# A change to a kernel

A Trainium2 kernel in raw Bass. Each change is traced through the code before it is run; then its result is given, and at the end why.

## The inputs

From the reference program:

~~~python
D_MODEL = 1024
BATCH = 1
SEQ = 2048
DEPTH = 1
DEC_BATCH = 1
DEC_SEQ = 64
PAST_LEN = 1024
CHUNK = 64
A_HEADS = 6
A_HEAD_DIM = 64
A_WIDTH = A_HEADS * A_HEAD_DIM
A_PAST_CHUNKS = 8
A_PAST_ROWS = A_PAST_CHUNKS * CHUNK
A_BAND = A_PAST_ROWS + CHUNK
A_REL_MIN = -(CHUNK - 1)
A_REL_MAX = 128
A_REL_SIZE = A_REL_MAX - A_REL_MIN + 1
ATT_SCALE = A_HEAD_DIM ** -0.5
B_HEADS = 6
B_HEAD_DIM = 64
B_WIDTH = B_HEADS * B_HEAD_DIM
B_GROUPS = 2
B_HPG = B_HEADS // B_GROUPS
B_STATE = 128
B_CONV = 4
B_CONV_DIM = B_WIDTH + 2 * B_GROUPS * B_STATE
SSD_CHUNK = 128
C_GROUPS = 4
C_GROUP_DIM = 64
C_WIDTH = C_GROUPS * C_GROUP_DIM
C_CHUNK = 128
D_MIX = A_WIDTH + B_WIDTH + C_WIDTH
IN_SIZES = (A_WIDTH, A_WIDTH, A_WIDTH, B_WIDTH, B_CONV_DIM, B_HEADS, C_WIDTH, C_WIDTH)
N_IN = 3 * A_WIDTH + B_WIDTH + B_CONV_DIM + B_HEADS + 2 * C_WIDTH
D_FF = 2816
FFN_CONV = 3
DN_ALPHA = (2 * DEPTH) ** 0.25
DN_BETA = (8 * DEPTH) ** -0.25
LN_EPS = 1e-5
RMS_EPS = 1e-5
~~~

The reference program's inputs, by name, type and shape:

~~~text
x_prompt: float32 [1, 2048, 1024]
x_sample: float32 [1, 64, 1024]
cache_attn_k: float32 [1, 1, 512, 6, 64]
cache_attn_v: float32 [1, 1, 512, 6, 64]
state_ssm: float32 [1, 1, 6, 64, 128]
state_ssm_conv: float32 [1, 1, 3, 896]
state_ffn_conv: float32 [1, 1, 2, 5632]
ln_in_g: float32 [1024]
ln_in_b: float32 [1024]
w_in: float32 [1, 1024, 2950]
attn_rel_bias: float32 [1, 6, 192]
ssm_conv_w: float32 [1, 4, 896]
ssm_conv_b: float32 [1, 896]
ssm_dt_bias: float32 [1, 6]
ssm_a_log: float32 [1, 6]
ssm_d: float32 [1, 6]
gmlp_w: float32 [1, 4, 128, 128]
gmlp_b: float32 [1, 4, 128]
mix_norm_g: float32 [1, 1024]
w_out: float32 [1, 1024, 1024]
ln1_g: float32 [1, 1024]
ln1_b: float32 [1, 1024]
ffn_w_in: float32 [1, 1024, 5632]
ffn_conv_w: float32 [1, 3, 5632]
ffn_conv_b: float32 [1, 5632]
ffn_w_out: float32 [1, 2816, 1024]
ln2_g: float32 [1, 1024]
ln2_b: float32 [1, 1024]
~~~

## The kernel

This version passes the check below. Parts that the changes do not touch are left out, as marked.

~~~python
import math
from contextlib import ExitStack
import concourse.bass as bass
from concourse import mybir
F32 = mybir.dt.float32
F32R = mybir.dt.float32r
ALU = mybir.AluOpType
ACT = mybir.ActivationFunctionType
P = 128
D = 1024
KD = D // P
SEQ = 2048
NSMP = 64
ROWS = SEQ + NSMP
NT = SEQ // P
CACHE = 512
HEADS = 6
HD = 64
AW = HEADS * HD
STATE = 128
XBC = AW + 4 * STATE
NXBC = XBC // P
CW = 256
CG = 4
DFF = 2816
# ... lines 26 to 29 left out
REL = 192
WIN = CACHE + P
# ... lines 32 to 36 left out
MO_AT = 102272
# ... lines 38 to 45 left out
    eng.nop(nofuse=True)
def tile_rows(t):
    if isinstance(t, int):
        return slice(t * P, t * P + (NSMP if t == NT else P))
    return bass.ds(t * P, P)
def n_rows(t):
    return NSMP if isinstance(t, int) and t == NT else P
# ... lines 53 to 55 left out
    def sb(self, name, shape, dt=F32):
        return self.ctx.enter_context(self.nc.sbuf_tensor(f"{self.stage}_{name}", shape, dt))
    def here(self):
        return -(-self.nc.sbuf_base // 32) * 32
    def over(self, name, at, shape, dt=F32):
        return self.nc.alloc_sbuf_tensor_at(f"{self.stage}_{name}", shape, dt, offset=at)
    def ps(self, name, shape):
        return self.ctx.enter_context(self.nc.psum_tensor(f"{self.stage}_{name}", shape, F32))
    def sem(self, name):
        return self.nc.alloc_semaphore(f"{self.stage}_{name}")
def bc_row(ap1d, n):
    return ap1d.rearrange("(a n) -> a n", a=1).to_broadcast([P, n])
# ... lines 68 to 76 left out
def project_rows(nc, d):
    d["sbuf_base"] = nc.sbuf_base
    d["steps"] = {name: nc.alloc_sbuf_tensor(f"dt_{name}", [P, NT + 1, HEADS], F32)
                  for name in ("dt", "dta", "ncum", "ecum", "dts", "etot")}
    with nc.cleanup_on_exit(), ExitStack() as ctx:
        m = Place(nc, ctx, "pr")
        cols = [(V0, 512), (V0 + 512, 256), (G0, CW), (DT0, HEADS + CW)]
        at = [0, 512, 768, 1024]
        NW = 1024 + HEADS + CW
        raw_at = m.here()
        w_raw = m.sb("w_raw", [P, KD, NW])
# ... lines 88 to 101 left out
        ident = m.sb("ident", [P, P])
# ... lines 103 to 106 left out
        w_loaded = [m.sem(f"w_loaded{k}") for k in range(KD)]
# ... lines 108 to 119 left out
        next_loaded = [m.sem(f"next_loaded{k}") for k in range(4)]
# ... lines 121 to 124 left out
        def tiles(eng, step, then=None, before_last=None, behind_loop=None):
            step(0, 0, 0)
            step(1, 1, 0)
            if then:
                then()
            with eng.Fori(1, 7) as i:
                step(2 * i, 0, i)
                step(2 * i + 1, 1, i)
            if behind_loop:
                behind_loop()
            for t in (14, 15, 16):
                if t == NT and before_last:
                    before_last()
                step(t, t % 2, t // 2)
# ... lines 139 to 162 left out
                    sp.dma_start(d["z_rows"][tile_rows(t), :], z_out[:n, p, :]).then_inc(y_stored[p], 16)
                    sp.dma_start(d["uv_rows"][tile_rows(t), :], uv_out[:n, p, :]).then_inc(y_stored[p], 16)
# ... lines 165 to 194 left out
                def load_next(k):
                    rows = slice(k * P, (k + 1) * P)
                    pool.dma_start(d["pf_w_raw"][:, k, 0:2 * AW], d["w_in"][rows, 0:2 * AW]).then_inc(next_loaded[k], 16)
                    pool.dma_start(d["pf_w_raw"][:, k, 2 * AW:], d["w_in"][rows, X0:X0 + XBC]).then_inc(next_loaded[k], 16)
# ... lines 199 to 362 left out
def project_features(nc, d):
    NC_, steps = NT + 1, d["steps"]
    with nc.cleanup_on_exit(), ExitStack() as ctx:
# ... lines 366 to 371 left out
        W = PFW
        dt, dta, ncum, ecum, dts, etot = (steps[name] for name in ("dt", "dta", "ncum", "ecum", "dts", "etot"))
        raw_at = m.here()
        assert raw_at == d["raw_at"]
        w_raw, w_raw_place = d["pf_w_raw"], m.sb("w_raw_place", [P, 4, W])
        xt, xt_place = d["pf_xt"], m.sb("xt_place", [P, 2, KD, GN])
        dt_bias, a_row = m.sb("dt_bias", [P, HEADS]), m.sb("a_row", [P, HEADS])
        bias = m.over("bias", raw_at, [P, HEADS, WIN])
# ... lines 380 to 385 left out
        d.update(at_q=at_q, at_k=at_k, at_v=at_v)
        ex, w2, num, den = (m.sb(name, [P, NC_, HEADS]) for name in ("ex", "w2", "num", "den"))
        ones, upper = m.sb("ones", [P, P]), m.sb("upper", [P, P])
# ... lines 389 to 395 left out
        NV = 8 * NXBC
        ident, vec_rows, vecs = m.sb("ident", [P, P]), m.sb("vec_rows", [NV, P]), m.sb("vecs", [P, 8, NXBC])
# ... lines 398 to 401 left out
        w_loaded = [m.sem(f"w_loaded{k}") for k in range(4)]
# ... lines 403 to 406 left out
        dt_loaded, const_done = m.sem("dt_loaded"), m.sem("const_done")
        chain_done, exp_done, dta_all_done, cum_done, ncum_done, decay_done = (m.sem("chain_done"), m.sem("exp_done"), m.sem("dta_all_done"),
                                                                              m.sem("cum_done"), m.sem("ncum_done"), m.sem("decay_done"))
# ... lines 410 to 423 left out
        def groups(eng, step, then=None):
# ... lines 425 to 448 left out
        def scale(j):
# ... lines 450 to 737 left out
class Band:
# ... lines 739 to 751 left out
    def key_blocks(self, k, n):
# ... lines 753 to 758 stand in the diff
        bias, bias_place = d["bias"], m.sb("bias_place", [P, HEADS, WIN])
        q, q_place = d["at_q"], m.sb("q_place", [P, 2, HEADS, P])
# ... lines 761 to 766 stand in the diff
        pt = m.sb("pt", [P, 2, 5, P])
# ... lines 768 to 773 stand in the diff
        zero_done, ident_done, ident_r_done = m.sem("zero_done"), m.sem("ident_done"), m.sem("ident_r_done")
        cache_loaded, cache_turned, cache_hi_done, cache_lo_done = (
            m.sem("cache_loaded"), m.sem("cache_turned"), m.sem("cache_hi_done"), m.sem("cache_lo_done"))
        loaded = [m.sem("loaded0"), m.sem("loaded1")]
        smp_loaded = m.sem("smp_loaded")
        s_done, biased, ntop_done, exp_done = m.sem("s_done"), m.sem("biased"), m.sem("ntop_done"), m.sem("exp_done")
# ... lines 780 to 788 stand in the diff
                step(Band(t - 1) if t else None, Band(t), Band(t + 1) if t < NT else None, t % 2)
            for t in range(LOOP0):
                straight(t)
            with eng.Fori(LOOP0 // 2, LOOP1 // 2) as i:
                for p in range(2):
                    t = 2 * i + p
                    step(Band(t - 1), Band(t), Band(t + 1), p)
            if before_last:
                before_last()
            for t in range(LOOP1, NT + 1):
                straight(t)
        def heads(eng, step, before_last=None):
# ... lines 801 to 818 left out
        def col(t):
            return slice(t, t + 1) if isinstance(t, int) else bass.ds(t, 1)
        def keys(e, h, blk, n=P):
            at = 2 * AW * e + h * P
# ... lines 823 to 831 left out
        with nc.Block() as block:
            @block.sync
            def _(sp):
                def load(b, p):
                    load_queries(sp, b, p)
                    if not (isinstance(b.t, int) and b.t <= READY):
                        load_keys(sp, b, p)
                load_keys(sp, Band(READY), READY % 2)
                def step(before, cur, after, p):
                    if after is not None and not (isinstance(after.t, int) and after.t == 1):
                        wait_if(sp, s_done, HEADS * cur.t)
                        alone(sp) if not isinstance(cur.t, int) else None
                        load(after, 1 - p)
# ... lines 845 to 847 left out
                tiles(sp, step, load_cache_v)
# ... lines 849 to 855 stand in the diff
                def move_caches():
# ... lines 857 to 860 left out
                    pool.dma_start(d["prompt_v"], d["v_rows"][SEQ - 512:SEQ, :]).then_inc(caches_stored, 16)
                    pool.dma_start(d["sample_v"], d["v_rows"][SEQ:ROWS, :]).then_inc(caches_stored, 16)
                    pool.dma_start(d["sample_gmlp_v"], d["uv_rows"][SEQ:ROWS, CW:]).then_inc(caches_stored, 16)
                def store_o(b, p):
                    pool.wait_ge(o_done, HEADS * (b.t + 1))
                    alone(pool)
                    pool.dma_start(d["mixed"][tile_rows(b.t), 0:AW], o[:b.nq, p, :]).then_inc(o_stored[p], 16)
                def step(before, cur, after, p):
                    if before is not None:
# ... lines 870 to 880 stand in the diff
                dve.tensor_copy(ident_r[:], ident[:, 0:HD]).then_inc(ident_r_done, 1)
# ... lines 882 to 943 left out
            def _(act):
                def exp(x):
# ... lines 946 to 948 left out
                    act.activation(s[:b.nq, h % 3, :b.width], s[:b.nq, h % 3, :b.width], ACT.Exp,
                                   bias=ntop[:b.nq, h:h + 1],
# ... lines 951 to 970 left out
            def _(pe):
# ... lines 972 to 989 left out
                def turn(x):
# ... lines 991 to 994 left out
                    for k in range(b.nb):
                        w = b.block_rows(k)
                        at = k * P if k < NFIRST else REST + (k - NFIRST) * P
# ... lines 998 to 1041 left out
                for b in range(5):
# ... lines 1043 to 1045 left out
                    for h in range(HEADS):
                        c = slice(h * HD, (h + 1) * HD)
                        pe.matmul(dst[:, c], keys(0, h, blk, n), ident_r[:], start=True, stop=False)
                        last = pe.matmul(dst[:, c], keys(1, h, blk, n), ident_r[:], start=False, stop=True)
# ... lines 1050 to 1058 stand in the diff
        at = MO_AT
        for name, shape, dt in (("w_raw", [P, KD, D], F32), ("w_hi", [P, KD, D], F32R), ("w_lo", [P, KD, D], F32R), ("mt_hi", [P, 2, KD, P], F32R),
                                ("mt_lo", [P, 2, KD, P], F32R), ("mx", [P, 2, D], F32), ("g_mix", [P, D], F32), ("ss", [P, 8], F32),
                                ("rms", [P, 8], F32), ("inv", [P, 8], F32)):
            mo[name] = m.over(f"mo_{name}", at, shape, dt)
            at += 4 * math.prod(shape[1:])
        mo_sq = m.over("mo_sq", MO_AT + 4 * D * (3 * KD - 1), [P, D])
        NC_ = NT + 1
# ... lines 1067 to 1088 stand in the diff
                                                                        m.sem("exp_done"), m.sem("cbm_done"), m.sem("mix_done"))
# ... lines 1090 to 1096 stand in the diff
            for t in range(4):
# ... lines 1098 to 1103 left out
            for t in range(12, NC_):
# ... lines 1105 to 1110 stand in the diff
            return a[:, col(t), :].rearrange("p a h -> p (a h)").unsqueeze(2).to_broadcast([P, HEADS, HD])
        def by_head(a):
            return a.rearrange("p (h c) -> p h c", h=HEADS)
# ... lines 1114 to 1151 stand in the diff
                pool.memset(ones[:], 1.0).then_inc(zero_done, 1)
                pool.wait_ge(zero_done, 2)
                pool.affine_select(out=upper[:], in_=ones[:], compare_op=ALU.is_ge, fill=0.0, base=0,
                                   pattern=[[1, P]], channel_multiplier=-1).then_inc(const_done, 1)
                def scale(t, p):
                    n = n_rows(t)
                    pool.wait_ge(rows_done, t + 1)
# ... lines 1159 to 1163 left out
                    pool.tensor_tensor(by_head(xdt[:n, p, :]), x, per_head(dt, t)[:n], ALU.mult)
# ... lines 1165 to 1194 stand in the diff
                    if not (isinstance(t, int) and t < 2):
# ... lines 1196 to 1211 stand in the diff
                        for s, (c, w) in enumerate(MIX_PARTS):
                            last = act.activation(mo_sq[:, c:c + w], mo["mx"][:, 0, c:c + w], ACT.Square, accum_out=mo["ss"][:, s:s + 1])
                        last.then_inc(mo["sq_done"], 1)
                def take_state(f):
                    act.wait_ge(fin_turned, f + 1)
                    act.copy(st_out[:, f], ps_st[:, 0:AW].rearrange("p (m n) -> p m n", m=3)).then_inc(fin_done, 1)
# ... lines 1218 to 1221 left out
                act.wait_ge(mo["m_turned"], 1)
                act.copy(mo["mt_hi"][:, 0], ps_a[:].rearrange("p (k c) -> p k c", k=KD)).then_inc(mo["m_hi_done"], 1)
# ... lines 1224 to 1251 stand in the diff
                    n = n_rows(t)
                    dve.wait_ge(exp_done, t + 1)
                    dve.wait_ge(cbm_done, t + 1)
                    if not (isinstance(t, int) and t < 2):
                        dve.wait_ge(diag_done, t - 1)
                    for g in range(2):
# ... lines 1258 to 1275 stand in the diff
                    dve.wait_ge(decayed_done, t + 1)
                    dve.tensor_tensor(state[:], decayed[:], ps_st[:, 0:AW], ALU.add).then_inc(state_done, 1)
                    if more:
                        mixing(t + 1, 1 - p)
                    dve.wait_ge(diag_done, t + 1)
# ... lines 1281 to 1294 stand in the diff
                def scale_next(t):
                    if t == NT:
                        dve.wait_ge(mo["sq_done"], 1)
                        dve.tensor_scalar(mo["ss"][:, 0:2], mo["ss"][:, 0:2], 1.0 / AW, EPS, ALU.mult, ALU.add)
                        dve.tensor_scalar(mo["ss"][:, 2:3], mo["ss"][:, 2:3], 1.0 / CW, EPS, ALU.mult, ALU.add).then_inc(mo["ms_done"], 1)
                        for k in range(MO_READY):
                            dve.wait_ge(mo["w_hi_done"], k + 1)
                            dve.tensor_tensor(mo["w_lo"][:, k, :], mo["w_raw"][:, k, :], mo["w_hi"][:, k, :].bitcast(F32),
# ... lines 1303 to 1312 left out
                dve.wait_ge(mo["m_hi_done"], 1)
                dve.tensor_tensor(mo["mt_lo"][:, 0], ps_a[:].rearrange("p (k c) -> p k c", k=KD), mo["mt_hi"][:, 0].bitcast(F32),
                                  ALU.subtract).then_inc(mo["m_lo_done"], 1)
            @block.tensor
# ... lines 1317 to 1343 stand in the diff
                    n = n_rows(t)
# ... lines 1345 to 1350 stand in the diff
                        c = slice(3 * g * HD, 3 * (g + 1) * HD)
# ... lines 1352 to 1362 stand in the diff
                    for h in range(HEADS):
# ... lines 1364 to 1375 stand in the diff
                        for k in range(KD):
                            last = pe.transpose(ps_a[:, k * P:(k + 1) * P], mo["mx"][:, 0, k * P:(k + 1) * P], ident[:])
                        last.then_inc(mo["m_turned"], 1)
# ... lines 1379 to 1392 left out
def mix_out(nc, d):
    names = ("xb_zeroed", "rest_loaded", "t_done", "x_hi_done", "x_lo_done", "s_done", "w_hi_done", "w_lo_done", "smp_stored")
    fu = {name: nc.alloc_semaphore(f"fu_{name}") for name in names}
    fu.update({name: [nc.alloc_semaphore(f"fu_{name}{i}") for i in range(2)] for name in ("xb_loaded", "y_stored", "yt_stored")})
    d["fu"] = fu
    with nc.cleanup_on_exit(), ExitStack() as ctx:
# ... lines 1399 to 1404 left out
        fu.update(at=fu_at, xb=xb, x_hi=x_hi, x_lo0=x_lo0, w=fu_w, w_sum=fu_sum)
# ... lines 1406 to 1408 left out
        mo = d["mo"]
        w_raw, w_hi, w_lo, mt_hi, mt_lo, mx, g_mix = (mo[name] for name in ("w_raw", "w_hi", "w_lo", "mt_hi", "mt_lo", "mx", "g_mix"))
# ... lines 1411 to 1413 left out
        ident = m.sb("ident", [P, P])
# ... lines 1415 to 1422 left out
        w_hi_done, w_lo_done, mx_loaded = mo["w_hi_done"], mo["w_lo_done"], mo["mx_loaded"]
        sq_done, ms_done, rms_done, inv_done, mx_done = (mo[name] for name in ("sq_done", "ms_done", "rms_done", "inv_done", "mx_done"))
        m_turned, m_hi_done, m_lo_done = mo["m_turned"], mo["m_hi_done"], mo["m_lo_done"]
# ... lines 1426 to 1432 left out
        def tiles(eng, step, also=None):
            step(0, 0, 0)
            step(1, 1, 0)
            with eng.Fori(1, 4) as i:
                step(2 * i, 0, i)
                step(2 * i + 1, 1, i)
            for t in range(8, NT + 1):
                if also and t < 14:
                    also(t)
                step(t, t % 2, t // 2)
        X_B11, X_B21, X_T2, X_T1, X_T3, X_B22, X_T4 = range(7)
# ... lines 1444 to 1451 stand in the diff
        def exists(t, ahead):
            return not isinstance(t, int) or t + ahead <= NT
        with nc.Block() as block:
            @block.sync
            def _(sp):
                def load_mx(t, p):
                    n = n_rows(t)
# ... lines 1459 to 1461 left out
                    sp.dma_start(mx[:n, p, :], d["mixed"][tile_rows(t), :]).then_inc(mx_loaded[p], 16)
# ... lines 1463 to 1476 left out
                def load_next(t):
                    if t != 8:
                        return
                    sp.wait_ge(w_lo_done, KD)
                    for half in range(2):
                        cols = slice(half * DFF, half * DFF + P)
                        sp.dma_start(unit_raw[:, half], d["ffn_w_in"][:, cols].rearrange("(k p) c -> p k c", p=P)).then_inc(unit_loaded, 16)
                    for p in range(2):
                        sp.wait_ge(yt_stored[p], 16 * 3)
                    low, high, r = slice(0, KH), slice(KH, KD), FU_ROWS
                    sp.dma_start(xb[:, X_B11, :, FU_H:first_rows], d["x1t"][:, low, 0:r]).then_inc(fu["xb_loaded"][0], 16)
                    sp.dma_start(xb[:, X_B21, :, FU_H:first_rows], d["x1t"][:, high, 0:r]).then_inc(fu["xb_loaded"][1], 16)
                    sp.dma_start(xb[:, X_T1, :, 0:first_rows], d["x1t"][:, low, r - FU_H:2 * r]).then_inc(fu["rest_loaded"], 16)
                    sp.dma_start(xb[:, X_B22, :, 0:first_rows], d["x1t"][:, high, r - FU_H:2 * r]).then_inc(fu["rest_loaded"], 16)
# ... lines 1491 to 1570 left out
            def _(dve):
                def scale(t, p):
# ... lines 1573 to 1711 left out
def ffn_up(nc, d):
    fd = {name: nc.alloc_semaphore(f"fd_{name}") for name in ("w_hi_done", "w_lo_done", "h_hi_done", "h_lo_done", "states_stored")}
    fd.update({name: [nc.alloc_semaphore(f"fd_{name}{i}") for i in range(n)] for name, n in (("w_loaded", 4), ("h_loaded", 4), ("h_stored", 2))})
    d["fd"] = fd
    with nc.cleanup_on_exit(), ExitStack() as ctx:
# ... lines 1717 to 1722 left out
        MT = 2 * KF
        NU = NQ * KF
        LASTP = SEQ - 2 * PW - 354
        GAP = H + LASTP
# ... lines 1727 to 1740 left out
        fd.update(raw=fd_raw, h_raw=fd_h_raw, h_hi=fd_h_hi, h_lo=fd_h_lo, w=fd_w)
        x_hi, x_hi_place = fu["x_hi"], m.sb("x_hi_place", [P, 7, KH, WX])
        part = m.sb("part", [P, 3, WX])
        vecs, ident = m.sb("vecs", [P, 6, MT]), m.sb("ident", [P, P])
# ... lines 1745 to 1750 left out
        w_raw = m.sb("w_raw", [P, 2, 2, KD, P])
# ... lines 1752 to 1758 left out
        ps_a, ps_b, ps_c, ps_v = m.ps("ps_a", [P, 2, 512]), m.ps("ps_b", [P, 2, 512]), m.ps("ps_c", [P, 2, 512]), m.ps("ps_v", [P, 512])
# ... lines 1760 to 1765 left out
        w_loaded = [{i: m.sem(f"w_loaded{p}_{i}") for i in range(W_S2, W_S4 + 1)} for p in range(2)]
# ... lines 1767 to 1911 left out
            def differences(eng, q):
                n = H + width(q)
                b11, b21, b12, b22 = (xb[:, s, :, :n] for s in (X_B11, X_B21, X_T1, X_B22))
                t1, t2, t3, t4 = (xb[:, s, :, :n] for s in (X_T1, X_T2, X_T3, X_T4))
                def t3_step():
                    eng.wait_ge(xb_loaded[0], loaded_x(q)[0])
                    eng.wait_ge(xb_loaded[1], loaded_x(q)[0])
                    eng.wait_ge(rest_loaded, loaded_x(q)[1])
                    eng.wait_ge(xb_zeroed, 2 if q == NQ - 1 else 1)
                    if q:
                        eng.wait_ge(x_lo_done, 7 * q)
                    eng.tensor_tensor(t3, b22, b12, ALU.subtract).then_inc(t_done, 1)
                def t1_step():
                    eng.wait_ge(t_done, 4 * q + 1)
                    eng.tensor_tensor(t1, b12, b11, ALU.subtract).then_inc(t_done, 1)
                def t2_step():
                    eng.wait_ge(t_done, 4 * q + 2)
                    eng.tensor_tensor(t2, b22, t1, ALU.subtract).then_inc(t_done, 1)
                def t4_step():
                    eng.wait_ge(t_done, 4 * q + 3)
                    eng.tensor_tensor(t4, b21, t2, ALU.subtract).then_inc(t_done, 1)
                return t3_step, t1_step, t2_step, t4_step
# ... lines 1934 to 2255 left out
        w_loaded, h_loaded, vec_loaded = fd["w_loaded"], fd["h_loaded"], m.sem("vec_loaded")
# ... lines 2257 to 2263 left out
        def tiles(eng, step):
            step(2, 0, 1)
            step(3, 1, 1)
            with eng.Fori(2, NT // 2) as i:
                step(2 * i, 0, i)
                step(2 * i + 1, 1, i)
            step(NT, 0, NT // 2)
# ... lines 2271 to 2456 left out
OUTPUTS = [
# ... lines 2458 to 2465 left out
SCRATCH = [
# ... lines 2467 to 2488 left out
~~~

## The check

Each version is built for the chip and then run in the instruction-level simulator with its race detector on. The run must end, and the outputs must be finite and agree with the reference within bounds. A version can fail by a data race, a semaphore race, a deadlock, NaN or inf, wrong values, a read of memory that it has not written, or a refusal by the build. The simulator fills memory that was never written with NaN and refuses most reads of bytes that still belong to an earlier tile. The race detector takes semaphore waits and drains, with what follows from them, as order. Queue order serves between TensorE's matmuls and transposes, except in the row-tile case below; on another engine it does not order a compute instruction's write after an earlier compute instruction's read, whatever the distance. It also counts as data races, when nothing orders them, two engines on one PSUM bank and 32-partition quadrant, reads included; two matmuls from different row tiles of one tiling mode into one bank and quadrant; and two Pool instructions in which different Q7 cores both read or both write the same 16 partitions, the cores being counted from each operand's start partition. A wait on an engine's compute instruction covers its earlier compute instructions. Most reads of SBUF or PSUM bytes last written under another tensor's name are refused, padding included.

## Change 1, to the kernel above

~~~diff
--- before.py
+++ after.py
@@ -753,6 +753,9 @@
         at = (k if k < CACHE // P else NT) if self.smp else self.first() + k
         return slice(at, at + n) if isinstance(at, int) else bass.ds(at, n)
 def attention(nc, d):
+    sg = {"o_stored": [nc.alloc_semaphore("at_o_stored0"), nc.alloc_semaphore("at_o_stored1")],
+          "rows_stored": nc.alloc_semaphore("at_rows_stored"), "caches_stored": nc.alloc_semaphore("at_caches_stored")}
+    d["sg"] = sg
     with nc.cleanup_on_exit(), ExitStack() as ctx:
         m = Place(nc, ctx, "at")
         assert m.here() == d["bias_at"]
@@ -761,6 +764,7 @@
         kr, v_all, kv_place = d["at_k"], d["at_v"], m.sb("kv_place", [P, NT + 1, 5 * AW])
         v = v_all[:, :, 4 * AW:]
         q_smp = m.sb("q_smp", [P, HEADS, NSMP], F32R)
+        cache_at = m.here()
         cache = m.sb("cache", [P, 4, HEADS, 2, HD])
         ident, ident_r = m.sb("ident", [P, P]), m.sb("ident_r", [P, HD], F32R)
         s = m.sb("s", [P, 3, WIN])
@@ -768,6 +772,12 @@
         top, ntop, total, inv = (m.sb("top", [P, HEADS]), m.sb("ntop", [P, HEADS]), m.sb("total", [P, HEADS]), m.sb("inv", [P, HEADS]))
         o = m.sb("o", [P, 2, AW])
         k_rows = m.sb("k_rows", [P, 5, AW])
+        for name, shape in (("xbc", [P, 2, NXBC, P]), ("z", [P, 2, AW]), ("uv", [P, 2, 2 * CW])):
+            sg[name] = m.sb(f"sg_{name}", shape)
+        at = cache_at
+        for name, shape in (("ws", [P, CG, P]), ("gb", [P, 8]), ("d_row", [P, 8]), ("st_in", [P, 3, P])):
+            sg[name] = m.over(f"sg_{name}", at, shape)
+            at += 4 * math.prod(shape[1:])
         ps_s, ps_t, ps_o = m.ps("ps_s", [P, 2, 1024]), m.ps("ps_t", [P, 1024]), m.ps("ps_o", [P, 2, 512])
         NFIRST, REST = 3, 512
         NO_REST = HEADS * NFIRST
@@ -780,9 +790,8 @@
         turned, pt_done = m.sem("turned"), m.sem("pt_done")
         rest_turned, rest_done = m.sem("rest_turned"), m.sem("rest_done")
         pv_done, inv_done, o_done = m.sem("pv_done"), m.sem("inv_done"), m.sem("o_done")
-        o_stored = [m.sem("o_stored0"), m.sem("o_stored1")]
-        rows_turned, rows_done, rows_stored = m.sem("rows_turned"), m.sem("rows_done"), m.sem("rows_stored")
-        caches_stored = m.sem("caches_stored")
+        o_stored, rows_stored, caches_stored = sg["o_stored"], sg["rows_stored"], sg["caches_stored"]
+        rows_turned, rows_done, next_loaded = m.sem("rows_turned"), m.sem("rows_done"), m.sem("next_loaded")
         LOOP0, LOOP1 = 6, 14
         def tiles(eng, step, before_last=None):
             def straight(t):
@@ -849,7 +858,6 @@
                 sp.wait_ge(rows_done, 5)
                 sp.dma_start(d["prompt_k"].rearrange("(b p) w -> p b w", p=P), k_rows[:, 0:4, :]).then_inc(rows_stored, 16)
                 sp.dma_start(d["sample_k"], k_rows[:NSMP, 4, :]).then_inc(rows_stored, 16)
-                sp.wait_ge(rows_stored, 32)
             @block.gpsimd
             def _(pool):
                 make_identity(pool, ident, zero_done, ident_done)
@@ -870,11 +878,19 @@
                         store_o(before, 1 - p)
                     if isinstance(cur.t, int) and cur.t == LOOP0 - 1:
                         move_caches()
-                tiles(pool, step)
+                def load_next():
+                    pool.wait_ge(cache_turned, HEADS)
+                    pool.dma_start(sg["d_row"][:, 0:HEADS], bc_row(d["ssm_d"], HEADS)).then_inc(next_loaded, 16)
+                    pool.dma_start(sg["ws"][:], d["gmlp_w"].rearrange("g i j -> i g j")).then_inc(next_loaded, 16)
+                    pool.dma_start(sg["gb"][:, 0:CG], d["gmlp_b"].rearrange("g i -> i g"), allow_slow_non_contiguous=True).then_inc(next_loaded, 16)
+                    pool.dma_start(sg["st_in"][:], d["state_ssm"].rearrange("(m p) n -> p m n", p=P)).then_inc(next_loaded, 16)
+                    for t in range(2):
+                        pool.dma_start(sg["xbc"][:, t], d["xbc_t"][:, :, tile_rows(t)]).then_inc(next_loaded, 16)
+                        pool.dma_start(sg["z"][:, t, :], d["z_rows"][tile_rows(t), :]).then_inc(next_loaded, 16)
+                        pool.dma_start(sg["uv"][:, t, :], d["uv_rows"][tile_rows(t), :]).then_inc(next_loaded, 16)
+                tiles(pool, step, load_next)
                 store_o(Band(NT), 0)
-                pool.wait_ge(o_stored[0], 16 * 9)
-                pool.wait_ge(o_stored[1], 16 * 8)
-                pool.wait_ge(caches_stored, 48)
+                pool.wait_ge(next_loaded, 16 * 10)
             @block.vector
             def _(dve):
                 dve.wait_ge(ident_done, 1)
@@ -1050,9 +1066,9 @@
                     last.then_inc(rows_turned, 1)
 def ssd_and_gmlp(nc, d):
     names = ("w_hi_done", "w_lo_done", "g_mix_loaded", "sq_done", "ms_done", "rms_done", "inv_done", "mx_done",
-             "m_turned", "m_hi_done", "m_lo_done", "fin_stored")
+             "m_turned", "m_hi_done", "m_lo_done", "fin_stored", "w_loaded")
     mo = {name: nc.alloc_semaphore(f"mo_{name}") for name in names}
-    mo.update({name: [nc.alloc_semaphore(f"mo_{name}{i}") for i in range(n)] for name, n in (("w_loaded", KD), ("mx_loaded", 2), ("o_stored", 2))})
+    mo.update({name: [nc.alloc_semaphore(f"mo_{name}{i}") for i in range(n)] for name, n in (("mx_loaded", 2), ("o_stored", 2), ("oc_stored", 2))})
     d["mo"] = mo
     with nc.cleanup_on_exit(), ExitStack() as ctx:
         m = Place(nc, ctx, "sg")
@@ -1067,22 +1083,26 @@
         st_out, ob, oc = m.sb("st_out", [P, 2, 3, P]), m.sb("ob", [P, 2, AW]), m.sb("oc", [P, 2, CW])
         ident, upper, ones = m.sb("ident", [P, P]), m.sb("upper", [P, P]), m.sb("ones", [P, P])
         dt, dta, ncum, ecum, dts, etot = (d["steps"][name] for name in ("dt", "dta", "ncum", "ecum", "dts", "etot"))
-        d_row = m.sb("d_row", [P, HEADS])
-        ws, wt, gb = m.sb("ws", [P, CG, P]), m.sb("wt", [P, CG, P]), m.sb("gb", [P, CG])
-        st_in = m.sb("st_in", [P, 3, P])
+        head = d["sg"]
+        d_row, ws, gb, st_in = (head[name] for name in ("d_row", "ws", "gb", "st_in"))
+        d_row = d_row[:, 0:HEADS]
+        wt = m.sb("wt", [P, CG, P])
         state = m.sb("state", [P, AW])
         decayed = m.sb("decayed", [P, AW])
-        xbc = m.sb("xbc", [P, 4, NXBC, P])
-        z, uv = m.sb("z", [P, 4, AW]), m.sb("uv", [P, 4, 2 * CW])
-        dta_t, ncum_t = m.sb("dta_t", [P, 2, HEADS]), m.sb("ncum_t", [P, 2, HEADS])
+        xbc_slots = m.sb("xbc", [P, 4, NXBC, P])
+        z_slots, uv_slots = m.sb("z", [P, 4, AW]), m.sb("uv", [P, 4, 2 * CW])
+        dta_parts = m.sb("dta_parts", [P, NC_, 2 * HEADS], F32R)
+        dta_t, cum_t = m.sb("dta_t", [P, 2, 2 * HEADS], F32R), m.sb("cum_t", [P, 2, HEADS])
+        upper_r = m.sb("upper_r", [P, P], F32R)
         rows = m.sb("rows", [P, 2, AW + 2 * STATE])
         xdt, xds, xd = m.sb("xdt", [P, 2, AW]), m.sb("xds", [P, 2, AW]), m.sb("xd", [P, 2, AW])
         seg, cbm, mix = m.sb("seg", [P, 2, HEADS, P]), m.sb("cbm", [P, 2, 2, P]), m.sb("mix", [P, 2, HEADS, P])
         y1, y2, y3 = m.sb("y1", [P, AW]), m.sb("y2", [P, AW]), m.sb("y3", [P, AW])
         ps_a, ps_r = m.ps("ps_a", [P, 1024]), m.ps("ps_r", [P, 1024])
         ps_c, ps_off, ps_diag, ps_st = m.ps("ps_c", [P, 512]), m.ps("ps_off", [P, 512]), m.ps("ps_diag", [P, 512]), m.ps("ps_st", [P, 512])
+        dta_hi_done, dta_lo_done, upper_r_done = m.sem("dta_hi_done"), m.sem("dta_lo_done"), m.sem("upper_r_done")
         zero_done, ident_done, const_done = m.sem("zero_done"), m.sem("ident_done"), m.sem("const_done")
-        small_loaded, wt_turned, wt_done = m.sem("small_loaded"), m.sem("wt_turned"), m.sem("wt_done")
+        wt_turned, wt_done = m.sem("wt_turned"), m.sem("wt_done")
         loaded = [m.sem(f"loaded{b}") for b in range(4)]
         dta_done, cum_done, rows_turned, cb_done = m.sem("dta_done"), m.sem("cum_done"), m.sem("rows_turned"), m.sem("cb_done")
         rows_done, seg_done, exp_done, cbm_done, mix_done = (m.sem("rows_done"), m.sem("seg_done"),
@@ -1090,7 +1110,7 @@
         scaled, off_done, st_done, diag_done, gm_done = m.sem("scaled"), m.sem("off_done"), m.sem("st_done"), m.sem("diag_done"), m.sem("gm_done")
         y1_done, y2_done, y3_done, ob_done, oc_done = m.sem("y1_done"), m.sem("y2_done"), m.sem("y3_done"), m.sem("ob_done"), m.sem("oc_done")
         decayed_done, state_done = m.sem("decayed_done"), m.sem("state_done")
-        o_stored, fin_stored = mo["o_stored"], mo["fin_stored"]
+        o_stored, oc_stored, fin_stored = mo["o_stored"], mo["oc_stored"], mo["fin_stored"]
         fin_turned, fin_done, init_turned = m.sem("fin_turned"), m.sem("fin_done"), m.sem("init_turned")
         assert m.here() <= MO_AT
         def chunks(eng, step, also=None):
@@ -1105,6 +1125,12 @@
                 if also:
                     also(t)
                 step(t, t % 4, t % 2, t // 4)
+        def in_place(t):
+            return isinstance(t, int) and t < 2
+        def slot(name, t, b):
+            if in_place(t):
+                return head[name][:, t]
+            return {"xbc": xbc_slots, "z": z_slots, "uv": uv_slots}[name][:, b]
         def col(t):
             return slice(t, t + 1) if isinstance(t, int) else bass.ds(t, 1)
         def per_head(a, t):
@@ -1114,38 +1140,42 @@
         with nc.Block() as block:
             @block.sync
             def _(sp):
-                sp.dma_start(d_row[:], bc_row(d["ssm_d"], HEADS)).then_inc(small_loaded, 16)
-                sp.dma_start(ws[:], d["gmlp_w"].rearrange("g i j -> i g j")).then_inc(small_loaded, 16)
                 def load(t, b):
                     n = n_rows(t)
-                    sp.dma_start(xbc[:, b, :, :n], d["xbc_t"][:, :, tile_rows(t)]).then_inc(loaded[b], 16)
-                    sp.dma_start(z[:n, b, :], d["z_rows"][tile_rows(t), :]).then_inc(loaded[b], 16)
-                    sp.dma_start(uv[:n, b, :], d["uv_rows"][tile_rows(t), :]).then_inc(loaded[b], 16)
-                load(0, 0)
-                sp.dma_start(gb[:], d["gmlp_b"].rearrange("g i -> i g"), allow_slow_non_contiguous=True).then_inc(small_loaded, 16)
-                sp.dma_start(st_in[:], d["state_ssm"].rearrange("(m p) n -> p m n", p=P)).then_inc(small_loaded, 16)
-                for t in range(1, 4):
-                    load(t, t)
+                    sp.dma_start(xbc_slots[:, b, :, :n], d["xbc_t"][:, :, tile_rows(t)]).then_inc(loaded[b], 16)
+                    sp.dma_start(z_slots[:n, b, :], d["z_rows"][tile_rows(t), :]).then_inc(loaded[b], 16)
+                    sp.dma_start(uv_slots[:n, b, :], d["uv_rows"][tile_rows(t), :]).then_inc(loaded[b], 16)
+                for t in range(2, 6):
+                    load(t, t % 4)
                 def step(t, b, p, i):
                     n = n_rows(t)
                     sp.wait_ge(oc_done, t + 1)
                     alone(sp)
-                    sp.dma_start(d["mixed"][tile_rows(t), 2 * AW:], oc[:n, p, :]).then_inc(o_stored[p], 16)
+                    sp.dma_start(d["mixed"][tile_rows(t), 2 * AW:], oc[:n, p, :]).then_inc(oc_stored[p], 16)
                     sp.wait_ge(ob_done, t + 1)
                     alone(sp)
                     sp.dma_start(d["mixed"][tile_rows(t), AW:2 * AW], ob[:n, p, :]).then_inc(o_stored[p], 16)
-                    if not isinstance(t, int) or t + 4 <= NT:
+                    if not isinstance(t, int) or 2 <= t and t + 4 <= NT:
                         load(t + 4, b)
+                    if isinstance(t, int) and t < 4:
+                        sp.dma_start(mo["w_raw"][:, t, :], d["w_out"][t * P:(t + 1) * P, :]).then_inc(mo["w_loaded"], 16)
+                    if not isinstance(t, int) and b % 2 == 0:
+                        k = 2 * i + 2 + b // 2
+                        sp.dma_start(mo["w_raw"][:, bass.ds(k, 1), :], d["w_out"][bass.ds(k * P, P), :].rearrange(
+                            "(a p) c -> p a c", a=1)).then_inc(mo["w_loaded"], 16)
                 def load_next(t):
                     if t == 4:
-                        for k in range(KD):
-                            sp.dma_start(mo["w_raw"][:, k, :], d["w_out"][k * P:(k + 1) * P, :]).then_inc(mo["w_loaded"][k], 16)
                         sp.dma_start(mo["g_mix"][:], bc_row(d["mix_norm_g"], D)).then_inc(mo["g_mix_loaded"], 16)
                     if t == 12:
                         for p in range(2):
-                            sp.wait_ge(o_stored[p], 32)
+                            sp.wait_ge(o_stored[p], 16)
+                            sp.wait_ge(oc_stored[p], 16)
                             sp.dma_start(mo["mx"][:, p, :], d["mixed"][tile_rows(p), :]).then_inc(mo["mx_loaded"][p], 16)
                 chunks(sp, step, load_next)
+                sp.wait_ge(head["o_stored"][0], 16 * 9)
+                sp.wait_ge(head["o_stored"][1], 16 * 8)
+                sp.wait_ge(head["rows_stored"], 32)
+                sp.wait_ge(head["caches_stored"], 48)
             @block.gpsimd
             def _(pool):
                 make_identity(pool, ident, zero_done, ident_done)
@@ -1165,30 +1195,42 @@
                     pool.tensor_tensor(by_head(xds[:n, p, :]), x, per_head(dts, t)[:n], ALU.mult)
                     pool.tensor_tensor(by_head(xd[:n, p, :]), x, d_row[:n, :].unsqueeze(2).to_broadcast([n, HEADS, HD]),
                                        ALU.mult).then_inc(scaled, 1)
-                def back(t, b, p, i):
-                    n = n_rows(t)
+                def decay(t):
                     pool.wait_ge(state_done, NT + 2 if isinstance(t, int) and t == NT else t + 1)
                     pool.tensor_tensor(by_head(decayed[:]), by_head(state[:]), per_head(etot, t), ALU.mult).then_inc(decayed_done, 1)
+                def gate(t, b, p, i):
+                    n = n_rows(t)
+                    pool.wait_ge(y3_done, t + 1)
+                    if not (isinstance(t, int) and t < 2):
+                        pool.wait_ge(o_stored[p], 16 * (2 * i + b // 2))
+                    pool.tensor_tensor(ob[:n, p, :], y3[:n, :], slot("z", t, b)[:n], ALU.mult).then_inc(ob_done, 1)
+                def add_own(t, p):
+                    n = n_rows(t)
                     pool.wait_ge(y1_done, t + 1)
                     wait_if(pool, y3_done, t)
                     pool.tensor_tensor(y2[:n, :], y1[:n, :], xd[:n, p, :], ALU.add).then_inc(y2_done, 1)
-                    pool.wait_ge(y3_done, t + 1)
-                    if not (isinstance(t, int) and t < 2):
-                        pool.wait_ge(o_stored[p], 32 * (2 * i + b // 2))
-                    pool.tensor_tensor(ob[:n, p, :], y3[:n, :], z[:n, b, :], ALU.mult).then_inc(ob_done, 1)
-                pool.wait_ge(small_loaded, 64)
                 scale(0, 0)
                 def step(t, b, p, i):
+                    decay(t)
                     if not isinstance(t, int) or t + 1 <= NT:
                         scale(t + 1, 1 - p)
-                    back(t, b, p, i)
+                    if not (isinstance(t, int) and t == 0):
+                        gate(t - 1, (b - 1) % 4, 1 - p, i if b else i - 1)
+                    add_own(t, p)
                 chunks(pool, step)
+                gate(NT, 0, 0, NT // 4)
                 pool.wait_ge(fin_done, 1)
                 pool.dma_start(d["prompt_ssm"].rearrange("(m p) n -> p m n", p=P), st_out[:, 0]).then_inc(fin_stored, 16)
                 pool.wait_ge(fin_done, 2)
                 pool.dma_start(d["sample_ssm"].rearrange("(m p) n -> p m n", p=P), st_out[:, 1]).then_inc(fin_stored, 16)
             @block.scalar
             def _(act):
+                def take_dta(t, p):
+                    if not (isinstance(t, int) and t < 2):
+                        act.wait_ge(cum_done, t - 1)
+                        act.wait_ge(seg_done, t - 1)
+                    act.activation(cum_t[:, p, :], ncum[:, col(t), :].rearrange("p a h -> p (a h)"), ACT.Copy, scale=-1.0)
+                    act.copy(dta_t[:, p, :], dta_parts[:, col(t), :].rearrange("p a h -> p (a h)")).then_inc(dta_done, 1)
                 def front(t, p):
                     n = n_rows(t)
                     act.wait_ge(rows_turned, t + 1)
@@ -1196,16 +1238,31 @@
                         act.wait_ge(scaled, t - 1)
                         act.wait_ge(st_done, t - 1)
                     act.copy(rows[:n, p, :], ps_r[:n, 0:AW + 2 * STATE]).then_inc(rows_done, 1)
+                    act.wait_ge(cum_done, t + 1)
+                    act.wait_ge(dta_done, t + 1)
+                    if not (isinstance(t, int) and t < 2):
+                        act.wait_ge(mix_done, t - 1)
+                    for h in range(HEADS):
+                        last = act.activation(seg[:n, p, h, :n], ps_a[:n, h * P:h * P + n], ACT.Relu, bias=cum_t[:n, p, h:h + 1], scale=-1.0)
+                    last.then_inc(seg_done, 1)
                     act.wait_ge(seg_done, t + 1)
-                    act.activation(seg[:n, p, :, :n], seg[:n, p, :, :n], ACT.Exp).then_inc(exp_done, 1)
+                    act.activation(seg[:n, p, :, :n], seg[:n, p, :, :n], ACT.Exp, scale=-1.0).then_inc(exp_done, 1)
+                act.copy(dta_parts[:, :, 0:HEADS], dta[:]).then_inc(dta_hi_done, 1)
+                act.wait_ge(dta_lo_done, 1)
+                take_dta(0, 0)
+                take_dta(1, 1)
+                act.wait_ge(const_done, 1)
+                act.copy(upper_r[:], upper[:]).then_inc(upper_r_done, 1)
                 front(0, 0)
                 def step(t, b, p, i):
+                    if not isinstance(t, int) or t + 2 <= NT:
+                        take_dta(t + 2, p)
                     if not isinstance(t, int) or t + 1 <= NT:
                         front(t + 1, 1 - p)
                 def split_next(t):
                     if 12 <= t < NT:
+                        act.wait_ge(mo["w_loaded"], 16 * KD)
                         for k in (2 * (t - 12), 2 * (t - 12) + 1):
-                            act.wait_ge(mo["w_loaded"][k], 16)
                             act.copy(mo["w_hi"][:, k, :], mo["w_raw"][:, k, :]).then_inc(mo["w_hi_done"], 1)
                     if t == NT - 1:
                         act.wait_ge(mo["mx_loaded"][0], 16)
@@ -1224,28 +1281,18 @@
                 take_state(1)
             @block.vector
             def _(dve):
+                dve.wait_ge(dta_hi_done, 1)
+                dve.tensor_tensor(dta_parts[:, :, HEADS:], dta[:], dta_parts[:, :, 0:HEADS].bitcast(F32), ALU.subtract).then_inc(dta_lo_done, 1)
                 dve.memset(state[:], 0.0).then_inc(state_done, 1)
                 def gmlp_weights():
                     dve.wait_ge(wt_turned, 1)
                     dve.tensor_tensor(wt[:], ps_off[:].rearrange("p (g j) -> p g j", g=CG),
                                       upper[:].unsqueeze(1).to_broadcast([P, CG, P]), ALU.mult).then_inc(wt_done, 1)
-                def take_dta(t, p):
-                    if not (isinstance(t, int) and t < 2):
-                        dve.wait_ge(cum_done, t - 1)
-                        dve.wait_ge(seg_done, t - 1)
-                    dve.tensor_copy(ncum_t[:, p, :], ncum[:, col(t), :].rearrange("p a h -> p (a h)"))
-                    dve.tensor_copy(dta_t[:, p, :], dta[:, col(t), :].rearrange("p a h -> p (a h)")).then_inc(dta_done, 1)
-                def differences(t, p):
-                    n = n_rows(t)
-                    dve.wait_ge(cum_done, t + 1)
-                    dve.wait_ge(dta_done, t + 1)
+                def causal(t, p):
+                    n = n_rows(t)
+                    dve.wait_ge(cb_done, t + 1)
                     if not (isinstance(t, int) and t < 2):
                         dve.wait_ge(mix_done, t - 1)
-                    for h in range(HEADS):
-                        last = dve.tensor_scalar(seg[:n, p, h, :n], ps_a[:n, h * P:h * P + n], ncum_t[:n, p, h:h + 1], 0.0,
-                                                 ALU.add, ALU.min)
-                    last.then_inc(seg_done, 1)
-                    dve.wait_ge(cb_done, t + 1)
                     dve.tensor_tensor(cbm[:n, p, :, :n], ps_c[:n, 0:2 * P].rearrange("p (g l) -> p g l", g=2)[:, :, :n],
                                       upper[:n, :n].unsqueeze(1).to_broadcast([n, 2, n]), ALU.mult).then_inc(cbm_done, 1)
                 def mixing(t, p):
@@ -1258,18 +1305,22 @@
                         last = dve.tensor_tensor(mix[:n, p, 3 * g:3 * g + 3, :n], seg[:n, p, 3 * g:3 * g + 3, :n],
                                                  cbm[:n, p, g, :n].unsqueeze(1).to_broadcast([n, 3, n]), ALU.mult)
                     last.then_inc(mix_done, 1)
-                take_dta(0, 0)
-                take_dta(1, 1)
                 gmlp_weights()
-                differences(0, 0)
+                causal(0, 0)
                 mixing(0, 0)
                 def step(t, b, p, i):
                     n = n_rows(t)
                     more = not isinstance(t, int) or t + 1 <= NT
-                    if not isinstance(t, int) or t + 2 <= NT:
-                        take_dta(t + 2, p)
                     if more:
-                        differences(t + 1, 1 - p)
+                        causal(t + 1, 1 - p)
+                    dve.wait_ge(gm_done, t + 1)
+                    if not (isinstance(t, int) and t < 2):
+                        dve.wait_ge(oc_stored[p], 16 * (2 * i + b // 2))
+                    for g in range(CG):
+                        c = slice(g * 64, g * 64 + 64)
+                        last = dve.scalar_tensor_tensor(out=oc[:n, p, c], in0=ps_c[:n, 2 * P + g * 64:2 * P + g * 64 + 64],
+                                                        scalar=gb[:n, g:g + 1], in1=slot("uv", t, b)[:n, c], op0=ALU.add, op1=ALU.mult)
+                    last.then_inc(oc_done, 1)
                     dve.wait_ge(off_done, t + 1)
                     wait_if(dve, y2_done, t)
                     dve.tensor_tensor(by_head(y1[:n, :]), by_head(ps_off[:n, 0:AW]), per_head(ecum, t)[:n], ALU.mult).then_inc(y1_done, 1)
@@ -1281,14 +1332,6 @@
                     dve.wait_ge(y2_done, t + 1)
                     wait_if(dve, ob_done, t)
                     dve.tensor_tensor(y3[:n, :], y2[:n, :], ps_diag[:n, 0:AW], ALU.add).then_inc(y3_done, 1)
-                    dve.wait_ge(gm_done, t + 1)
-                    if not (isinstance(t, int) and t < 2):
-                        dve.wait_ge(o_stored[p], 32 * (2 * i + b // 2))
-                    for g in range(CG):
-                        c = slice(g * 64, g * 64 + 64)
-                        last = dve.scalar_tensor_tensor(out=oc[:n, p, c], in0=ps_c[:n, 2 * P + g * 64:2 * P + g * 64 + 64],
-                                                        scalar=gb[:n, g:g + 1], in1=uv[:n, b, c], op0=ALU.add, op1=ALU.mult)
-                    last.then_inc(oc_done, 1)
                     if isinstance(t, int) and t == NT - 1:
                         dve.wait_ge(init_turned, 1)
                         dve.tensor_copy(state[:], ps_st[:, 0:AW]).then_inc(state_done, 1)
@@ -1317,27 +1360,31 @@
             def _(pe):
                 pe.wait_ge(const_done, 1)
                 pe.wait_ge(ident_done, 1)
-                pe.wait_ge(small_loaded, 64)
                 for g in range(CG):
                     last = pe.transpose(ps_off[:, g * P:(g + 1) * P], ws[:, g, :], ident[:])
                 last.then_inc(wt_turned, 1)
                 def front(t, b, p, i):
                     n = n_rows(t)
-                    pe.wait_ge(loaded[b], 48 * (i + 1))
+                    if not in_place(t):
+                        pe.wait_ge(loaded[b], 48 * (i + 1) - (48 if b < 2 else 0))
+                    xbc = slot("xbc", t, b)
                     wait_if(pe, rows_done, t)
                     for j in range(5):
-                        last = pe.transpose(ps_r[:n, j * P:(j + 1) * P], xbc[:, b, j, :n], ident[:])
+                        last = pe.transpose(ps_r[:n, j * P:(j + 1) * P], xbc[:, j, :n], ident[:])
                     last.then_inc(rows_turned, 1)
                     pe.wait_ge(dta_done, t + 1)
                     wait_if(pe, seg_done, t)
+                    if isinstance(t, int) and t == 0:
+                        pe.wait_ge(upper_r_done, 1)
                     for h in range(HEADS):
-                        last = pe.matmul(ps_a[:n, h * P:h * P + n], dta_t[:n, p, h:h + 1].to_broadcast([n, n]), upper[:n, :n],
-                                         start=True, stop=True)
+                        for e in range(2):
+                            steps = dta_t[:n, p, e * HEADS + h:e * HEADS + h + 1].to_broadcast([n, n])
+                            last = pe.matmul(ps_a[:n, h * P:h * P + n], steps, upper_r[:n, :n], start=e == 0, stop=e == 1)
                     last.then_inc(cum_done, 1)
                     wait_if(pe, cbm_done, t)
                     wait_if(pe, oc_done, t - 1)
                     for g in range(2):
-                        last = pe.matmul(ps_c[:n, g * P:g * P + n], xbc[:, b, 3 + g, :n], xbc[:, b, 5 + g, :n], start=True, stop=True)
+                        last = pe.matmul(ps_c[:n, g * P:g * P + n], xbc[:, 3 + g, :n], xbc[:, 5 + g, :n], start=True, stop=True)
                     last.then_inc(cb_done, 1)
                 front(0, 0, 0, 0)
                 def step(t, b, p, i):
@@ -1345,6 +1392,15 @@
                     more = not isinstance(t, int) or t + 1 <= NT
                     if more:
                         front(t + 1, (b + 1) % 4, 1 - p, i + (b + 1) // 4)
+                    else:
+                        pe.wait_ge(oc_done, t)
+                        pe.wait_ge(cbm_done, t + 1)
+                    if isinstance(t, int) and t == 0:
+                        pe.wait_ge(wt_done, 1)
+                    for g in range(CG):
+                        last = pe.matmul(ps_c[:n, 2 * P + g * 64:2 * P + g * 64 + 64], wt[:n, g, :n],
+                                         slot("uv", t, b)[:n, CW + g * 64:CW + (g + 1) * 64], start=True, stop=True)
+                    last.then_inc(gm_done, 1)
                     pe.wait_ge(scaled, t + 1)
                     pe.wait_ge(state_done, NT + 2 if isinstance(t, int) and t == NT else t + 1)
                     for g in range(2):
@@ -1352,11 +1408,9 @@
                         last = pe.matmul(ps_st[:, c], rows[:n, p, AW + g * P:AW + (g + 1) * P], xds[:n, p, c], start=True, stop=True)
                     last.then_inc(st_done, 1)
                     wait_if(pe, y1_done, t)
-                    if isinstance(t, int) and t == 0:
-                        pe.wait_ge(wt_done, 1)
                     for g in range(2):
                         c = slice(3 * g * HD, 3 * (g + 1) * HD)
-                        last = pe.matmul(ps_off[:n, c], xbc[:, b, 5 + g, :n], state[:, c], start=True, stop=True)
+                        last = pe.matmul(ps_off[:n, c], slot("xbc", t, b)[:, 5 + g, :n], state[:, c], start=True, stop=True)
                     last.then_inc(off_done, 1)
                     pe.wait_ge(mix_done, t + 1)
                     wait_if(pe, y3_done, t)
@@ -1364,12 +1418,6 @@
                         c = slice(h * HD, (h + 1) * HD)
                         last = pe.matmul(ps_diag[:n, c], mix[:n, p, h, :n], xdt[:n, p, c], start=True, stop=True)
                     last.then_inc(diag_done, 1)
-                    if more:
-                        pe.wait_ge(cbm_done, t + 2)
-                    for g in range(CG):
-                        last = pe.matmul(ps_c[:n, 2 * P + g * 64:2 * P + g * 64 + 64], wt[:n, g, :n],
-                                         uv[:n, b, CW + g * 64:CW + (g + 1) * 64], start=True, stop=True)
-                    last.then_inc(gm_done, 1)
                     if isinstance(t, int) and t == NT:
                         pe.wait_ge(mo["mx_done"], 1)
                         pe.wait_ge(seg_done, NC_)
@@ -1444,8 +1492,9 @@
         W_A11, W_A12, W_S2, W_S1, W_S3, W_S4 = range(6)
         first_rows = FU_H + FU_ROWS
         def landed(eng):
-            eng.wait_ge(mo["o_stored"][0], 32 * 9)
-            eng.wait_ge(mo["o_stored"][1], 32 * 8)
+            for stored in (mo["o_stored"], mo["oc_stored"]):
+                eng.wait_ge(stored[0], 16 * 9)
+                eng.wait_ge(stored[1], 16 * 8)
             eng.wait_ge(mo["fin_stored"], 32)
         def early(t):
             return isinstance(t, int) and t < 2
~~~

### Trace

1. The hunks in order.
- Attention header: `o_stored`, `rows_stored` and `caches_stored` move to `sg`, allocated outside the stage.
- Attention buffers: new `sg_xbc`, `sg_z`, `sg_uv`; `ws`, `gb`, `d_row`, `st_in` are laid over `cache` at `cache_at`.
- Attention sp and pool: the closing waits on stores are removed. `load_next` issues ten loads on `next_loaded`, and pool waits 160.
- ssd header: one `w_loaded` semaphore, a new `oc_stored` pair, F32R `dta_parts`, `dta_t`, `upper_r`, and new `cum_t`.
- ssd sp: tiles 0 and 1 are read in place, slots are loaded from tile 2, `w_out` loads are spread over steps, and the store waits move to the end.
- ssd pool: `back` is split into `decay`, `gate` and `add_own`, with `gate` one tile late.
- ssd act: it takes over `take_dta` and the `seg` differences.
- ssd dve: `differences` becomes `causal`, and the `oc` product moves to the front of the step.
- ssd pe: cumulative sums become two F32R matmuls per head. The gmlp matmuls into `ps_c` move from the end of the step to just after `front(t + 1)`.
- mix_out: `landed` waits on both store pairs.

2. Overlay bytes over `cache`. `cache` is 4·6·2·64·4 = 12288 bytes; the overlays take 2048 + 32 + 32 + 1536 = 3648, so they fit. Is `cache` still being read when they land? `pool.wait_ge(cache_turned, HEADS)` precedes the loads. The PE consumers are in left-out lines, and the name and count fit one increment per head.

3. Slot counts. Initial loads are t = 2, 3, 4, 5 into b = 2, 3, 0, 1. For t = 4, b = 0, i = 1 the PE waits 48·2 − 48 = 48, which is the first load of slot 0. For t = 2, b = 2, i = 0 it waits 48. For t = 8, i = 2 it waits 96, the second load of slot 0. Reloads start at t = 2 with tile 6 in slot 2. The last, t = 12, loads tile 16 into slot 0. The counts agree.

4. `w_out` parts. Steps 0 to 3 load k = 0 to 3. In the loop, k = `2 * i + 2 + b // 2` gives 4, 5 for i = 1 and 6, 7 for i = 2. Act waits for all 128 at t = 12, so sharing one semaphore is harmless: only the full count is used.

5. Store counts. `o_stored[p]` and `oc_stored[p]` each rise 16 per tile. For t = 4 (i = 1, b = 0), dve waits `16 * (2 * i + b // 2)` = 32, meaning tiles 0 and 2 on p = 0. In `gate(t - 1, (b - 1) % 4, 1 - p, i if b else i - 1)`, t = 4 gives tile 3, b 3, i 0: 16·(0 + 1) = 16, tile 1 stored. Right. The closing `gate(NT, 0, 0, NT // 4)` waits 16·8 = 128: tiles 0 to 14 on p = 0. Right.

6. Differences on act. The old form is min(ps_a + ncum, 0). The new form is Relu(−ps_a + cum_t) with `cum_t` = −ncum, then Exp at scale −1: exp(−max(−(ps_a + ncum), 0)), the same value. `ps_a` is read by act only after `cum_done`, and PE rewrites it after `wait_if(pe, seg_done, t)`. That bank pair is closed.

7. Now `ps_c`, shape [P, 512] fp32 = 2048 bytes, exactly one bank. Columns 0 to 255 hold the cb products, columns 256 to 511 the gmlp products. The PE writes both; dve reads the first half in `causal` and the second in the `oc` product. Which waits keep PE writes away from dve reads?

8. The removed block was `if more: pe.wait_ge(cbm_done, t + 2)` ahead of the gmlp matmuls. In the new order the PE at step t runs `front(t + 1, ...)`, whose last group ends with `last.then_inc(cb_done, 1)`. It then goes on to `last = pe.matmul(ps_c[:n, 2 * P + g * 64:...` with no wait in the `more` branch, except `wt_done` at t = 0. The `cbm_done` wait stands only in the `else`.

9. First trip, t = 0. `front(1)` waits `cbm_done` ≥ 1 (`wait_if(pe, cbm_done, t)` with t = 1), so `causal(0)` has finished reading. The PE writes cb for tile 1 and raises `cb_done` to 2. Dve, in step 0, enters `causal(1, 1)`: `dve.wait_ge(cb_done, t + 1)` = 2, then reads `ps_c[:n, 0:2 * P]`. Meanwhile the PE passes `wt_done` ≥ 1, raised before `causal(0)`, and issues the four gmlp matmuls into columns 256 to 511 of the same bank, partitions 0 to 127.

10. Does anything else order that read and those writes? The dve read is ordered after the cb matmuls only; `cb_done` is raised before the gmlp matmuls. The PE's next wait on dve work for tile 1 is `mix_done`, later in the step. `dve.wait_ge(gm_done, t + 1)` comes after `causal(t + 1)` in dve's stream and protects only the `oc` read. So nothing orders them in either direction. Disjoint columns do not help: the Trainium skill's PSUM page says a TensorE write and a VectorE read of one bank and quadrant collide even at disjoint columns.

11. Middle trip, t = 6: cb for tile 7 raises `cb_done` to 8, `causal(7)` waits for 8 and reads, and gmlp for tile 6 writes the same bank with no `cbm_done` ≥ 8 wait. The pattern repeats for every t from 0 to 15. At t = 16 the `else` waits `cbm_done` ≥ 17, so the last trip is closed.

12. The moved store waits. `k_rows` is a DMA source in attention, stored by sp, and its stores are now explicitly awaited only at the end of sp's ssd stream. `k_rows` starts 182656 bytes past `bias_at`, inside the span from `MO_AT` that `mo` buffers cover. Act and dve write such buffers near t = 15 and 16 without that semaphore. Exact addresses depend on a base not printed, so a second race is possible there.

13. `gb` sits 155648 bytes past `bias_at`, also in the `mo` span, and is read through t = 16. Whether `w_hi` or the ready part of `w_lo` covers it earlier depends on that base and on `MO_READY`, both unprinted. Any such fault falls at t = 14 or later.

14. Weighing. The `ps_c` conflict between the gmlp matmuls and `causal(t + 1)` is independent of addresses and is met at the first step. Queue order and semaphores give no order there. The forecast is a data race, by PSUM bank conflict, ahead of the later possible faults.

Verdict before the run: it fails with a data race (chance of passing: 4 in 100).

### Result

The version failed with a data race.

~~~text
PsumBankConflict: PSUM bank conflict (core 0): DVE READ(sg_ps_c) and the earlier PE WRITE(sg_ps_c) both use PSUM bank 4, partitions 0-31, and nothing orders them: the earlier instruction is PE instruction #4939 and engine DVE is only synchronized with PE instructions through #4935.
Prior Instruction I-9890 :  PE Matmult out=[dt.float32@sg_ps_c_set+448:[[512, 128], [1, 64]]] in=[dt.float32@at_sg_uv_set+448:[[1024, 128], [1, 64]], dt.float32@sg_wt_set+384:[[512, 128], [1, 128]]] start_tensor_calc=True stop_tensor_calc=True tile_size=(128, 128) tile_position=(0, 0)  update:S[sg_gm_done]++1
Current Instruction I-9483 : DVE TensorTensor wait:S[sg_cb_done]>=2 out=[dt.float32@sg_cbm_set+256:[[512, 128], [1, 256]]] in=[dt.float32@sg_ps_c_set:[[512, 128], [1, 256]], dt.float32@sg_upper_set:[[128, 128], [0, 2], [1, 128]]] op=AluOpType.mult  update:S[sg_cbm_done]++1
~~~

## Trying a fix

Steps 8 to 10 found this fault. PE instruction #4939 is the last tile-0 gmlp matmul, g = 3, writing `sg_ps_c` from column 448. The DVE read is `causal(1, 1)`, which waits only for `sg_cb_done` >= 2 and so knows PE through #4935, the last cb matmul. The removed `cbm_done` wait must return in the `more` branch.

~~~diff
--- before.py
+++ after.py
@@ -1393,4 +1393,5 @@
                     if more:
                         front(t + 1, (b + 1) % 4, 1 - p, i + (b + 1) // 4)
+                        pe.wait_ge(cbm_done, t + 2)
                     else:
                         pe.wait_ge(oc_done, t)
~~~

`causal(t + 1)` raises `cbm_done` to t + 2 after its read, so the gmlp matmuls now follow it. That read itself waits only for `cb_done` and older mixes, raised before the new wait, and the dve work in front of it needs no PE work behind the new wait, so no cycle appears. The `oc` read is closed by `gm_done` and the next front's `oc_done` wait. The open risks are those of steps 12 and 13: unfinished `k_rows` stores under `mt_hi`, and `gb` likely under `w_lo`. Chance of passing: 57 in 100.

The patched version passed the check.

The run confirms that the restored wait ends the bank conflict and that no fault follows it in the simulator; the patched version was not run on a chip. It is a cure: the gmlp matmuls keep their new place right after `front(t + 1)`, and they now start after `causal(t + 1)`, whose read uses the same bank. The wait also holds the PE work behind them in the step until that read, and the dve work in front of it, is done. "must return in the `more` branch" is too strong: gmlp matmuls ahead of the cb matmuls would be covered by `cb_done` as far as `causal(t + 1)` goes. `gb` "likely under `w_lo`" was a guess; no such race appeared.

## Why change 1 failed

The deciding rule is that two engines may not use one PSUM bank and 32-partition quadrant without order, whatever the columns. It comes from the check and from the Trainium skill's PSUM page. Before the change, `if more: pe.wait_ge(cbm_done, t + 2)` ahead of the gmlp matmuls kept it. By that page a chip running the two together raises `PSUM_COLLISION`, and colliding reads mostly return wrong data. No chip run of this kernel is shown.

The trace in hindsight. Steps 8 to 10 decided it. One detail is false. Step 10 says "The PE's next wait on dve work for tile 1 is `mix_done`, later in the step". In step 0 that wait is `mix_done` ≥ 1, which is tile 0; the first PE wait covering `causal(1)` is `wait_if(pe, cbm_done, t)` in `front(2)`. The conclusion is unchanged.

Steps 12 and 13 suspected late overlaps with `mo` buffers, resting on an unprinted base and `MO_READY`. The patched version keeps those lines and passed, so the check found no race there; nothing is settled for the chip. Step 2 rested on left-out PE lines.

To carry over. When matmuls move within a TensorE stream, list the waits that stood before them and find every other engine's access to the same PSUM bank, other columns included. A semaphore raised before the moved matmuls does not cover them.
